# A change to a kernel

A Trainium2 kernel in raw Bass. Each change is traced through the code before it is run; then its result is given, and at the end why.

## The inputs

From the reference program:

~~~python
D_MODEL = 1024
BATCH = 1
SEQ = 256
DEPTH = 2
GRID_W = 64
CTX_LEN = 256
NA_HEAD_DIM = 64
NA_HEADS = (D_MODEL // 2) // NA_HEAD_DIM
NA_WIDTH = NA_HEADS * NA_HEAD_DIM
NA_KH = 8
NA_KW = 16
ML_HEAD_DIM = 128
ML_HEADS = (D_MODEL // 2) // ML_HEAD_DIM
ML_WIDTH = ML_HEADS * ML_HEAD_DIM
ML_CHUNK = 128
ML_GATE_CAP = 15.0
AB_IN_WIDTH = 3 * NA_WIDTH + 4 * ML_WIDTH + 4 * ML_HEADS
RW_HEAD_DIM = 64
RW_HEADS = D_MODEL // RW_HEAD_DIM
RW_DECAY_LORA = 64
RW_AAA_LORA = 64
RW_GATE_LORA = 160
RW_GN_EPS = 64e-5
D_FF = 4 * D_MODEL
ROPE_BASE = 10000.0
NORM_EPS = 1e-6
DEPTH_2 = 1
CHUNK = 64
CONV_K = 4
GDN_HEADS = D_MODEL // 128
GDN_DK = 128
GDN_DV = 128
GDN_QK = GDN_HEADS * GDN_DK
GDN_V = GDN_HEADS * GDN_DV
GDN_CONV_CH = 2 * GDN_QK + GDN_V
SSD_P = 64
SSD_HEADS = D_MODEL // SSD_P
SSD_G = 2
SSD_N = 128
SSD_INNER = SSD_HEADS * SSD_P
SSD_BC = SSD_G * SSD_N
SSD_CONV_CH = SSD_INNER + 2 * SSD_BC
MIX_WIDTH = GDN_V + SSD_INNER
N_EXPERTS = 32
TOP_K = 4
D_FF_2 = D_MODEL
def setup_inputs(seed=0):
    out = dict(first_inputs(seed))
    for name, value in second_inputs(seed + 1).items():
        if name != "x":
            out[name + "_2"] = value
    return out
def setup_inputs(seed=0):
    import zlib
    import numpy as np
    out = dict(_drawn_inputs(seed))
    spreads = {}
    factors = {'na_q_norm': 8.0,
     'na_k_norm': 8.0,
     'na_rpb': 8.0,
     'ml_head_norm': 3.933,
     'rw_w1': 8.0,
     'rw_w2': 8.0,
     'rw_a0': 3.806,
     'rw_lnx_w': 3.173,
     'rw_lnx_b': 6.42,
     'norm2_g_2': 3.041,
     'ssd_d_2': 8.0}
    for name, (base, spread) in spreads.items():
        noise = np.random.default_rng([zlib.crc32(name.encode()), seed]).standard_normal(out[name].shape)
        drawn = base * np.exp(spread * noise) if base else spread * noise
        out[name] = jnp.asarray(drawn.astype(out[name].dtype))
    for name, factor in factors.items():
        out[name] = (out[name] * factor).astype(out[name].dtype)
    return out
~~~

## The kernel

This version passes the check below. Parts that the changes do not touch are left out, as marked.

~~~python
import math
from contextlib import ExitStack
import numpy as np
import concourse.bass as bass
from concourse import mybir
F32 = mybir.dt.float32
U32 = mybir.dt.uint32
I32 = mybir.dt.int32
BF16 = mybir.dt.bfloat16
F32R = mybir.dt.float32r
ALU = mybir.AluOpType
ACT = mybir.ActivationFunctionType
AX = mybir.AxisListType
P = 128
D = 1024
# ... lines 16 to 21 left out
SLOTS = 3
SLOT = KT * 512
NA_H, NA_D = 8, 64
# ... lines 25 to 28 left out
RW_H, RW_D = 16, 64
# ... lines 30 to 36 left out
N_EXP, TOP_K = 32, 4
SWI_ALPHA, SWI_LIMIT = 1.702, 7.0
LEVELS = 7
# ... lines 40 to 60 left out
CH = 64
C2_ID, C2_LOS, C2_UPS, C2_LO, C2_UP = range(5)
C2_LVL = 5
HALF_LEVELS = LEVELS - 1
# ... lines 65 to 69 left out
    for level in range(HALF_LEVELS):
# ... lines 71 to 121 left out
    def link(self, ins):
        self.mark(ins)
        self.wait()
# ... lines 125 to 127 left out
class Ring:
    def __init__(self, nc):
        self.nc = nc
        self.buf = nc.alloc_sbuf_tensor("ring", [P, SLOTS, SLOT], F32)
        self.rounded = rounded_alias(nc, self.buf)
        self.loaded = [nc.alloc_semaphore(f"ring_loaded_{i}") for i in range(SLOTS)]
        self.gemm_done = nc.alloc_semaphore("gemm_done")
        self.plan, self.after = [], []
# ... lines 136 to 155 left out
    def take(self, pe):
        i = self.used
        pe.wait_ge(self.loaded[i % SLOTS], 16 * (i // SLOTS + 1))
        self.used += 1
        return self.view(i)
# ... lines 161 to 176 left out
def rep(ap, n, at=1):
    x = ap.unsqueeze(at)
    shape = list(x.shape)
    shape[at] = n
    return x.to_broadcast(shape)
# ... lines 182 to 206 left out
    def take(self, pe, k):
        pe.wait_ge(self.s_low, k + 1)
        return self.parts(k)
# ... lines 210 to 229 left out
        banks = ph.ps("bank", [P, 8, 512])
# ... lines 231 to 303 left out
        self.row = ph.sb("mod_row", [P, 2, 512])
# ... lines 305 to 317 left out
    def copy(self, act, n):
        act.wait_ge(self.ring.gemm_done, self.done0 + n + 1)
        if n >= 2:
            act.wait_ge(self.s_mod, n - 1)
        self.g.nc.scalar.copy(self.row[:, n % 2, :], self.pr[:, n % 2, :]).then_inc(self.s_row, 1)
# ... lines 323 to 419 left out
def norm_T(g, name, tiles, dst, scale, shift, gain=None, off=0, fetch=None, modulate=None, lead=2, tokens=None):
# ... lines 421 to 513 left out
def turn(g, name, jobs, after=None):
# ... lines 515 to 562 left out
        banks = ph.ps("bank", [P, 8, 512])
# ... lines 564 to 664 left out
def ab_prepare(g, pa, pb, rows, rope, gates, bm, win, rpb_cols, window, const, modulate):
    nc, ring = g.nc, g.ring
    with Phase(g, "abprep") as ph:
# ... lines 668 to 672 left out
        s_ms, s_rt, s_g, s_t = ph.sem("mean"), ph.sem("root"), ph.sem("gates"), ph.sem("tanh")
# ... lines 674 to 770 left out
def attention(g, proj, qT, kT, catT, bm):
    nc = g.nc
    scale = NA_D ** -0.5
    KINDS = ((2,), (3,), (0, 1))
    units = [(p, q) for p in range(NA_H // 2) for q in range(3)]
    N = len(units)
    with Phase(g, "attn") as ph:
# ... lines 778 to 781 left out
        S = ph.ps("scores", [P, 3, 2, 512])
        O = ph.ps("outT", [P, 2, 512])
        s_s, s_mx, s_e, s_r, s_dg, s_t = (ph.sem(n) for n in ("scores", "max", "exp", "inverse_sum", "diagonal", "turned"))
# ... lines 785 to 791 left out
        with nc.Block() as block:
            @block.vector
            def _(dve):
                ch = Chain(dve, own)
                v = nc.vector
                def top(u):
# ... lines 798 to 800 left out
                    if q < 2:
                        lat = S[:, u % 3, :, 256:512]
# ... lines 803 to 842 left out
            def _(act):
                def exps(u):
                    p, q = units[u]
                    act.wait_ge(s_mx, u + 1)
                    if u >= 2:
                        act.wait_ge(s_t, u - 1)
                    w = 512 // len(KINDS[q])
                    for a in range(2):
                        for k in range(len(KINDS[q])):
                            j = a * len(KINDS[q]) + k
                            sl = slice(w * k, w * k + w)
                            ins = nc.scalar.activation(pr[:, u % 2, a, sl], S[:, u % 3, a, sl], ACT.Exp,
                                                       bias=st[:, u % 3, 1, j:j + 1], scale=scale,
                                                       accum_out=st[:, u % 3, 2, j:j + 1])
                    ins.then_inc(s_e, 1)
# ... lines 858 to 966 left out
def mlstm(g, proj, qT, kT, rowo, colg, sel, head_row, hs, back):
# ... lines 968 to 981 left out
    with Phase(g, "mlstm") as ph:
# ... lines 983 to 1003 left out
        with nc.Block() as block:
            @block.vector
            def _(dve):
# ... lines 1007 to 1012 left out
                def diagonal(u):
# ... lines 1014 to 1017 left out
                    for s in range(TT):
                        ins = v.tensor_scalar(w_of(u, s, slice(s * P, s * P + P)), gb[:, d, s * P:(s + 1) * P], colg[:, s, 2 * d, h:h + 1], 0.0,
                                              ALU.add, ALU.min)
                    ins.then_inc(s_dg, 1)
                def product(u):
# ... lines 1023 to 1025 left out
                    for s in range(TT):
                        dve.wait_ge(s_raw, TT * h + (s + 1 if s < 2 else TT))
                        for cols in runs(used[d][s]):
                            w = w_of(u, s, cols)
                            ins = v.tensor_tensor(w, raw_of(s, cols), w, ALU.mult)
                    ins.then_inc(s_w, 1)
# ... lines 1032 to 1074 left out
            def _(act):
# ... lines 1076 to 1080 left out
                def exps(u):
                    h, d = units[u]
                    act.wait_ge(s_dg, u + 1)
                    nc.scalar.activation(diag_of(u), diag_of(u), ACT.Exp).then_inc(s_dx, 1)
                    for s in range(TT):
                        for cols in runs([t for t in used[d][s] if t != s]):
                            ins = nc.scalar.activation(w_of(u, s, cols), gb[:, d, cols], ACT.Exp,
                                                       bias=colg[:, s, 2 * d, h:h + 1])
                    ins.then_inc(s_x, 1)
# ... lines 1090 to 1192 left out
def rw_project(g, mu, krow, lw, bias_rows, scr, low_w, low_a, sg0, sg1, b16, pick, s_st, stage):
# ... lines 1194 to 1197 left out
    N = len(units)
    chunk_end = [sum((u[0], u[1]) <= (p, c) for u in units) for p in range(3) for c in range(2)]
    KK_UNITS = 2 * TT
    with Phase(g, "rwproj") as ph:
# ... lines 1202 to 1212 left out
        banks = ph.ps("bank", [P, BANKS, 512])
# ... lines 1214 to 1227 left out
        with nc.Block() as block:
# ... lines 1229 to 1353 left out
            def _(dve):
                ch = Chain(dve, own)
                v = nc.vector
                def mix(m):
                    p, t = mixes[m]
                    col = PROJ[p][1]
                    for kt in range(KT):
                        ins = v.scalar_tensor_tensor(out=xs[:, kt, tok(t)], in0=xx[:, kt, tok(t)], scalar=mu[:, col, kt:kt + 1],
                                                     in1=g.xT[:, kt, tok(t)], op0=ALU.mult, op1=ALU.add)
                    ins.then_inc(s_mix, 1)
# ... lines 1364 to 1368 left out
                def sums(u):
                    dve.wait_ge(s_sq, u + 1)
                    v.tensor_reduce(ss[:, 0, 8 * u:8 * u + 8], heads8(sq[:, 0:512]), AX.X, ALU.add).then_inc(s_ss, 1)
# ... lines 1372 to 1427 left out
DECAY = math.exp(-0.5)
def rw_chunks(g, scr, low_w, low_a, w2, a2, ctab, b16, pick, rows, y, coef, tables, s_stored):
    nc = g.nc
    M8 = KT
    with Phase(g, "rwkv") as ph:
        ldk = ph.sb("loaded", [P, 3, D])
        K_, KK_, R_ = range(3)
        vs = [g.x[:, b, :] for b in range(2)]
        at = [ph.sb(f"A{b}", [P, D]) for b in range(2)]
        bt = [ph.sb(f"B{b}", [P, D]) for b in range(2)]
        kt_ = [ph.sb(f"K{b}", [P, D]) for b in range(2)]
        rt = g.tmp
        tr = g.xT[:, :, :].rearrange("p a b -> p (a b)").rearrange("p (q a b) -> p q a b", q=4, a=M8)
        st = [ph.sb(f"state{b}", [P, M8, CH]) for b in range(3)]
        pc = [ph.sb(f"chunk_decay{b}", [P, M8, 2]) for b in range(2)]
        L, X, Y, T, Lo, MT, RB, RK = ([ph.sb(f"{n}{l}", [P, M8, CH]) for l in range(2)]
                                      for n in ("L", "X", "Y", "T", "Lo", "mat_KA", "mat_BR", "mat_KR"))
        banks = [ph.ps(f"lane{l}", [P, 4, 512]) for l in range(2)]
        n = lambda x: ph.sem(x)
        two = lambda x: [ph.sem(f"{x}{l}") for l in range(2)]
        s_ldk, s_ldv, s_til = n("k_loaded"), n("v_loaded"), n("tilde")
        s_wl, s_al, s_tot, s_cum = n("w_logits"), n("a_logits"), n("totals"), n("cum")
        s_sw, s_sa, s_pc, s_ei, s_at, s_ea = n("w"), n("a"), n("chunk_decay"), n("exp_in"), n("cum_before"), n("exp_a")
# ... lines 1451 to 1458 stand in the diff
        steps = [(0, t) for t in (0, 1, 2, 3)] + [(1, t) for t in (1, 0, 3, 2)]
        N = len(steps)
        lat = lambda i: steps[i][1] >= 2
        last_of_dir = lambda i: i % 4 == 3
        order = lambda i: (0, 1) if steps[i][0] == 0 else (1, 0)
        cs = lambda c: slice(CH * c, CH * c + CH)
        lanes = lambda tile: tile.rearrange("p (m l c) -> p m l c", l=2, c=CH)
        small = lambda b: ctab[:, b * CH:(b + 1) * CH]
        wide = lambda b: ctab[:, N_SMALL * CH + b * P:N_SMALL * CH + (b + 1) * P]
        chunk_of = ctab[:, N_SMALL * CH + 2 * P:N_SMALL * CH + 2 * P + 2]
# ... lines 1469 to 1478 stand in the diff
            def _(sync):
                for i, (d, t) in enumerate(steps):
                    if i:
                        sync.wait_ge(s_til, i)
                    for q, name in enumerate(("k", "kk", "r")):
                        if i == 0:
                            continue
                        if name == "r" and not lat(i):
# ... lines 1487 to 1490 left out
                        sync.dma_start(ldk[:, q, :], scr[name][t - (2 if name == "r" else 0)]).then_inc(s_ldk, 16)
                    if i >= 2:
                        sync.wait_ge(s_g[1], i - 1)
                    if i >= 2 and lat(i - 2):
                        sync.wait_ge(s_y0[1], sum(lat(j) for j in range(i - 1)))
# ... lines 1496 to 1500 left out
            def _(pool):
# ... lines 1502 to 1504 left out
                for i, (d, t) in enumerate(steps):
                    masks = [(m, l) for m in (RB, RK) for l in range(2)] if lat(i) else []
                    incl = small(C2_UP if d == 0 else C2_LO)
                    for k in range(1, HALF_LEVELS):
                        for l in range(2):
                            take(s_l[l] if k == 1 else s_t[l])
                            v.tensor_tensor(Lo[l][:, :, :], L[l][:, :, :],
                                            rep(small(C2_LVL + HALF_LEVELS * d + k), M8), ALU.mult).then_inc(s_lo[l], 1)
# ... lines 1513 to 1519 left out
            def _(pe):
# ... lines 1521 to 1555 left out
                def products(i):
                    A, B, K, R = range(4)
                    jobs = ((A, B, 0, s_pl), (K, A, 3, s_pm), (B, R, 1, s_prb), (K, R, 2, s_prk))
                    for lhs, rh, q, s in jobs[:4 if lat(i) else 2]:
                        for m in range(M8):
                            for l, c in QUADS:
                                mm = nc.tensor.matmul(banks[l][cs(c), q, m * CH:m * CH + CH], tr[cs(l), lhs, m, cs(c)],
                                                      tr[cs(l), rh, m, cs(c)], start=True, stop=True)
                                if m == M8 - 1 and c != l:
                                    mm.then_inc(s[l], 1)
                def first_level(i, l):
                    take(s_x0[l])
                    take(s_l[l])
                    if lat(i):
                        take(s_rb[l])
# ... lines 1571 to 1606 stand in the diff
                            mm = nc.tensor.matmul(banks[l][cs(c), 3, m * CH:m * CH + CH], MT[l][cs(c), m, :],
                                                  lanes(vs[i % 2])[cs(c), m, l, :], start=True, stop=True)
                    mm.then_inc(s_mv[l], 1)
                def solve(i, l):
# ... lines 1611 to 1623 stand in the diff
                    b, k, v = (lanes(x) for x in (bt[i % 2][:, :], kt_[i % 2][:, :], vs[i % 2]))
                    w = lanes(at[i % 2][:, :])
                    for l in range(2):
                        take(s_wc[l])
                    for m in range(M8):
                        for c, l in QUADS:
                            mm = nc.tensor.matmul(banks[c][cs(l), 1, m * CH:m * CH + CH], w[cs(c), m, l, :], b[cs(c), m, l, :],
# ... lines 1631 to 1704 left out
                for i in range(N):
                    nxt = i + 1 < N
# ... lines 1707 to 1748 left out
                        turn_in(i + 1, q)
                    if nxt:
                        turned(i + 1, nq - 2, nq)
                    if lat(i):
                        for l in range(2):
                            take(s_yo[l])
# ... lines 1755 to 1761 stand in the diff
                        take(s)
                        nc.scalar.activation(dst[i % 2][:, j * 512:j * 512 + 512], banks[j][:, 3, :], ACT.Sigmoid).then_inc(done, 1)
                def decay(i):
                    take(s_tot)
                    nc.scalar.activation(pc[i % 2][:, :, :], banks[0][:, 3, 0:16].rearrange("p (a b) -> p a b", b=2),
                                         ACT.Exp, scale=-DECAY).then_inc(s_pc, 1)
                def exps(i):
# ... lines 1769 to 1780 stand in the diff
                        nc.scalar.copy(tr[:, q, 4:8, :], banks[1][:, (3, 0)[q % 2], :].rearrange("p (a b) -> p a b", a=4))\
                            .then_inc(s_tra, 1)
                def copy(dst, src, ready, done):
                    take(ready)
                    nc.scalar.copy(dst, heads(src)).then_inc(done, 1)
                for name in ("w2", "a2", "masks"):
                    tables[name].issue(act)
                act.dma_start(ldk[:, K_, :], scr["k"][steps[0][1]]).then_inc(s_ldk, 16)
                act.dma_start(ldk[:, KK_, :], scr["kk"][steps[0][1]]).then_inc(s_ldk, 16)
# ... lines 1790 to 1795 left out
                exps(0)
                exp_a(0)
                turned(0, 0, 4 if lat(0) else 3)
                for i in range(N):
                    nxt = i + 1 < N
                    if lat(i):
                        for l in range(2):
                            copy(RB[l][:, :, :], banks[l][:, 1, :], s_prb[l], s_rb[l])
# ... lines 1804 to 1830 stand in the diff
                        copy(lanes(at[i % 2][:, :])[:, :, l, :], banks[l][:, 0, :], s_w[l], s_wc[l])
                    for c in range(2):
                        copy(T[c][:, :, :], banks[c][:, 3, :], s_g[c], s_gc[c])
                    if nxt:
                        turned(i + 1, 0, 4 if lat(i + 1) else 3)
            @block.vector
            def _(dve):
                ch, take = Chain(dve, own), Take(dve)
                v = nc.vector
                def mix_k(i):
                    k = kt_[i % 2][:, :]
                    take(s_sa, 2)
                    take(s_ldk, 16 * (3 if lat(i) else 2))
                    if i == 0:
                        tables["ka"].wait(dve)
                        tables["masks"].wait(dve)
                    ch.link(v.scalar_tensor_tensor(out=k, in0=bt[i % 2][:, :], scalar=-1.0, in1=rows["ka"],
# ... lines 1848 to 1859 stand in the diff
                    for j in range(2):
                        take(s_ei, 2 if lat(i) else 1)
                        sl = slice(j * 512, j * 512 + 512)
                        ch.mark(v.tensor_tensor(at[i % 2][:, sl], banks[j][:, 3, :], at[i % 2][:, sl], ALU.subtract))
                    ch.wait()
                    v.sem_inc(s_at, 1)
                def scale(i):
                    e_a, e_i, e_r = (tr[:, q, :, :].rearrange("p a b -> p (a b)") for q in range(3))
                    a, b, k = at[i % 2][:, :], bt[i % 2][:, :], kt_[i % 2][:, :]
                    ch.mark(v.tensor_tensor(b, b, e_i, ALU.mult))
                    ch.mark(v.tensor_tensor(k, k, e_i, ALU.mult))
                    if lat(i):
                        ch.mark(v.tensor_tensor(rt[:, :], ldk[:, R_, :], e_r, ALU.mult))
                    take(s_ea)
                    ch.mark(v.scalar_tensor_tensor(out=a, in0=e_a, scalar=-1.0, in1=ldk[:, KK_, :], op0=ALU.mult, op1=ALU.mult))
                    ch.wait()
                    v.sem_inc(s_til, 1)
                def turned(i, first, last):
                    for q in range(first, last):
                        take(s_tr, 2)
                        v.tensor_copy(tr[:, q, 0:4, :], banks[0][:, (3, 0)[q % 2], :].rearrange("p (a b) -> p a b", a=4))\
                            .then_inc(s_trd, 1)
                def chain(i, j):
                    c = order(i)[j]
                    new = st[(2 * i + j + 1) % 3][:, :, :]
                    take(s_ch)
                    take(s_gc[c])
# ... lines 1887 to 1894 stand in the diff
                for i, (d, t) in enumerate(steps):
                    nxt = i + 1 < N
                    if i % 4 == 0:
                        v.memset(st[(2 * i) % 3][:, :, :], 0.0).then_inc(s_s, 1)
                    strict_lo, strict_up = (C2_LOS, C2_UPS) if d == 0 else (C2_UPS, C2_LOS)
                    level0 = small(C2_LVL + HALF_LEVELS * d)
                    for l in range(2):
                        take(s_pl[l])
                        ch.link(v.tensor_tensor(Lo[l][:, :, :], heads(banks[l][:, 0, :]), rep(level0, M8), ALU.mult))
                        v.tensor_tensor(T[l][:, :, :], Lo[l][:, :, :], rep(small(C2_ID), M8), ALU.add).then_inc(s_x0[l], 1)
                        take(s_x0[l])
                        v.tensor_tensor(L[l][:, :, :], heads(banks[l][:, 0, :]), rep(small(strict_lo), M8), ALU.mult)\
                            .then_inc(s_l[l], 1)
                    for l in range(2):
# ... lines 1909 to 1937 stand in the diff
                    for c in order(i):
# ... lines 1939 to 1944 stand in the diff
                            v.tensor_tensor(Lo[c][:, :, :], heads(banks[c][:, 0, :]), tr[:, 3, :, cs(c)], ALU.add)\
                                .then_inc(s_qtc[c], 1)
                    chain(i, 0)
                    if nxt:
                        turned(i + 1, 0, 1)
# ... lines 1950 to 1964 left out
def rw_readout(g, y, coef, v, rows, sg0, sg1, g2a, g2b, out, modulate):
    nc = g.nc
    with Phase(g, "rwread") as ph:
# ... lines 1968 to 1972 left out
        with nc.Block() as block:
# ... lines 1974 to 1996 left out
            def _(dve):
                ch = Chain(dve, own)
                m.zero(dve)
                heads = lambda a: a.rearrange("p (h d) -> p h d", h=RW_H)
# ... lines 2001 to 2012 left out
                for t in range(2):
# ... lines 2014 to 2022 left out
                    for j in range(2):
                        dve.wait_ge(s_mm, 2 * t + j + 1)
                        sl = slice(j * 512, j * 512 + 512)
# ... lines 2026 to 2028 left out
def gd_conv(g, feat, taps, bias, x_high, x_low):
# ... lines 2030 to 2033 left out
    with Phase(g, "gdconv") as ph:
# ... lines 2035 to 2040 left out
        banks = ph.ps("bank", [P, 5, 512])
# ... lines 2042 to 2054 left out
        with nc.Block() as block:
# ... lines 2056 to 2135 left out
            def _(dve):
                ch = Chain(dve, own)
                def scale(n):
                    dve.wait_ge(s_sp, n + 1)
                    if n == 0:
                        dve.wait_ge(s_out, NH)
                    v = feat[:, 2 * n:2 * n + 2, :]
                    nc.vector.scalar_tensor_tensor(out=v, in0=v, scalar=P ** -0.5 if 2 * n < GD_H else 1.0,
                                                   in1=spread[:, n % 2, :].rearrange("p (a b) -> p a b", a=2),
                                                   op0=ALU.mult, op1=ALU.mult).then_inc(s_unit, 1)
                for k in range(DEPTH):
                    weights.low(dve, k)
                for f in range(F):
# ... lines 2149 to 2153 left out
                    for j in range(1, 4):
                        ins = nc.vector.scalar_tensor_tensor(out=a, in0=pad[:, f % 4, j:j + 256],
# ... lines 2156 to 2159 left out
                        else:
                            ins.then_inc(s_acc, 1)
# ... lines 2162 to 2174 left out
def gd_gates(g, p2, rows, beta, dt, ga, cums):
    nc = g.nc
    with Phase(g, "gdgates") as ph:
# ... lines 2178 to 2182 left out
        with nc.Block() as block:
# ... lines 2184 to 2204 left out
            def _(act):
                act.wait_ge(s_z, 1)
                nc.scalar.activation(az[:, :, :], az[:, :, :], ACT.Exp, scale=-1.0).then_inc(s_a, 1)
# ... lines 2208 to 2210 left out
                nc.scalar.activation(ea[:, :], rows[:, 24:48], ACT.Exp).then_inc(s_a, 1)
# ... lines 2212 to 2220 left out
def gd_chunks(g, feat, ktok, vtok, beta, ga, cums, og, table):
    nc = g.nc
    with Phase(g, "gdn") as ph:
        M8 = GD_H
# ... lines 2225 to 2230 left out
        L, X, Y, T, Lo = ([ph.sb(f"{n}{i}", [P, M8, CH]) for i in range(2)] for n in ("L", "X", "Y", "T", "Lo"))
        us = [ph.sb(f"U{l}", [P, 4, P]) for l in range(2)]
        st = [g.tmp[:, 512 * l:512 * l + 512].rearrange("p (h c) -> p h c", h=4) for l in range(2)]
        ex = ph.sb("exps", [P, 3, 2, 8])
# ... lines 2235 to 2240 left out
        banks = [ph.ps(f"lane{l}", [P, 4, 512]) for l in range(2)]
        own, s_c, s_ce = ph.sem("chain"), ph.sem("cols"), ph.sem("cols_exp")
        two = lambda x: [ph.sem(f"{x}{l}") for l in range(2)]
        s_wide, s_gb, s_dif, s_pos, s_expL, s_neg, s_expT = (two(x) for x in ("wide", "gb", "dif", "pos", "expL", "neg", "expT"))
        s_row, s_mL, s_mT, s_L, s_M, s_rhs = (two(x) for x in ("rowmask", "decL", "decT", "L", "M", "rhs"))
        s_l0, s_x0, s_lo, s_t, s_tc, s_yr, s_yc, s_xr, s_xc = (two(x) for x in (
            "L0", "X0", "level", "T", "T_copied", "Y_ready", "Y_copied", "X_ready", "X_copied"))
        s_join, s_joinc, s_off, s_full, s_zero = two("join"), two("join_copied"), two("off"), two("full"), ph.sem("zeroed")
# ... lines 2249 to 2251 left out
        cs = lambda c: slice(CH * c, CH * c + CH)
        other = lambda m, c: cs(c if m % 2 == 0 else 1 - c)
        place = lambda m: 4 * (1 - m % 2) + m // 2
        T_of = lambda i, m: T[i][:, 4 * (m % 2) + m // 2, :]
        Y_of = lambda i, m: Y[i][:, place(m), :]
        t_bank = lambda i, m: banks[i][:, m % 2, 64 * (m // 2):64 * (m // 2) + 64]
        y_bank = lambda i, m: banks[i][:, 1 - m % 2, 256 + 64 * (m // 2):320 + 64 * (m // 2)]
        pair = lambda tile: tile.rearrange("p (q a) c -> p q (a c)", q=2)
        cells = [(i, l) for i in range(2) for l in range(2)]
        with nc.Block() as block:
# ... lines 2262 to 2266 left out
            def _(dve):
# ... lines 2268 to 2293 left out
                def start(i):
                    for l in range(2):
                        take(s_L[l])
                    v.tensor_tensor(Lo[i][:, :, :], L[i][:, :, :], rep(levels[:, 0, :], M8), ALU.mult).then_inc(s_l0[i], 1)
                    take(s_l0[i])
                    v.tensor_tensor(T[i][:, :, :], Lo[i][:, :, :], rep(ident[:, :], M8), ALU.add).then_inc(s_x0[i], 1)
# ... lines 2300 to 2329 left out
                for k in range(HALF_LEVELS):
                    for i in range(2):
                        take(s_yr[i])
                        if k:
                            v.tensor_tensor(pair(Y[i][:, :, :]), banks[i][:, 0:2, 256:512], pair(Y[i][:, :, :]), ALU.add)\
                                .then_inc(s_yc[i], 1)
                        else:
                            take(s_xc[i])
                            take.n[s_xc[i].name] += HALF_LEVELS - 1
                            v.tensor_copy(pair(Y[i][:, :, :]), banks[i][:, 0:2, 256:512]).then_inc(s_yc[i], 1)
                for i in range(2):
                    take(s_yc[i], HALF_LEVELS)
                    for c in range(2):
                        v.tensor_copy(Yf[i][cs(c), :, cs(c)], Y[i][cs(c), :, :]).then_inc(s_full[i], 1)
                for i in range(2):
                    take(s_off[i])
                    v.tensor_copy(Yf[i][cs(0), :, cs(1)].rearrange("p (q a) c -> p q a c", q=2),
                                  banks[i][cs(0), 0:2, 256:512].rearrange("p q (a c) -> p q a c", c=CH)).then_inc(s_full[i], 1)
# ... lines 2348 to 2371 left out
            def _(pool):
# ... lines 2373 to 2393 left out
                for k in range(1, HALF_LEVELS):
                    for i in range(2):
                        take(s_yr[i] if k == 1 else s_t[i])
                        v.tensor_tensor(Lo[i][:, :, :], L[i][:, :, :], rep(levels[:, k, :], M8), ALU.mult).then_inc(s_lo[i], 1)
            @block.scalar
            def _(act):
                take = Take(act)
                def decays(i, l):
# ... lines 2402 to 2406 left out
                    nc.scalar.activation(decL[l], decL[l], ACT.Exp, scale=-1.0).then_inc(s_expL[l], 1)
                    nc.scalar.activation(decT[i][l], dif[l], ACT.Relu, scale=-1.0).then_inc(s_neg[l], 1)
                    take(s_neg[l])
                    nc.scalar.activation(decT[i][l], decT[i][l], ACT.Exp, scale=-1.0).then_inc(s_expT[l], 1)
                take(s_c, 2)
                nc.scalar.activation(ex[:, 0, :, :], cums[:, 0:2, 0:8], ACT.Exp).then_inc(s_ce, 1)
                nc.scalar.activation(ex[:, 1, :, :], ex[:, 1, :, :], ACT.Exp).then_inc(s_ce, 1)
                for i, l in cells:
                    decays(i, l)
                for i in range(2):
                    take(s_yr[i])
                    for q in range(2):
                        ins = nc.scalar.copy(X[i][:, :, :].rearrange("p (a q) c -> p a q c", q=2)[:, :, q, :],
                                             banks[i][:, 1 + q, 0:256].rearrange("p (a c) -> p a c", c=CH))
                    ins.then_inc(s_xc[i], 1)
                for k in range(1, HALF_LEVELS):
                    for i in range(2):
                        take(s_t[i])
                        nc.scalar.copy(pair(T[i][:, :, :]), banks[i][:, 0:2, 0:256]).then_inc(s_tc[i], 1)
                    for i in range(2):
                        take(s_xr[i])
                        nc.scalar.copy(X[i][:, :, :], banks[i][:, 2, :].rearrange("p (m c) -> p m c", m=M8)).then_inc(s_xc[i], 1)
                for i in range(2):
                    take(s_join[i])
                    for q in range(2):
                        nc.scalar.copy(T[i][cs(q), 4 * q:4 * q + 4, :],
                                       banks[i][cs(q), q, 0:256].rearrange("p (a c) -> p a c", c=CH)).then_inc(s_joinc[i], 1)
# ... lines 2434 to 2734 left out
        banks = ph.ps("bank", [P, 4, 512])
# ... lines 2736 to 2762 left out
def router(g, rw, rb, iota, bdown, acc, rank, topg, XgT, table, S, gsel):
    nc = g.nc
    with Phase(g, "router") as ph:
# ... lines 2766 to 2782 left out
        two = ph.sb("over_two_items", [N_EXP, P])
# ... lines 2784 to 2786 left out
        pt = ph.ps("small", [P, 2, 512])
        pb = ph.ps("wide", [P, 4, 512])
        s_ld, s_l, s_t, s_e, s_g, s_gt, s_gc, s_b, own = (ph.sem(x) for x in (
# ... lines 2790 to 2953 left out
def experts(g, w_gu, w_down, b_gu, XgT, table, y_dram):
    nc, ring = g.nc, g.ring
    base = ring.used
    U, V, C = GU_UNITS, DN_UNITS, 256
    assert SLOTS == 3 and ring.issued == base + SLOTS
    with Phase(g, "experts") as ph:
# ... lines 2960 to 2974 left out
        s_t, s_tc, s_y, s_st, s_end = (ph.sem(x) for x in ("turned", "turned_copied", "y", "stored", "end"))
        def unit(u):
            if u < 2 * SLOTS:
                flat = ring.buf[:, (base + u // 2) % SLOTS, (u % 2) * 2048:(u % 2) * 2048 + 2048]
            elif u < U:
                flat = g.xT[:, :, :].rearrange("p a b -> p (a b)")[:, (u - 6) * 2048:(u - 5) * 2048]
# ... lines 2981 to 3228 left out
def layer0(g, a, ident, const, x_in):
# ... lines 3230 to 3232 left out
    with ExitStack() as outer:
        osb = lambda n, s, dt=F32: outer.enter_context(nc.sbuf_tensor(n, s, dt))
        pb = osb("projB", [P, TT, 2064])
        gates = osb("gates", [P, TT, 16])
        small = osb("small", [P, 16 + 64 + 64])
# ... lines 3238 to 3278 left out
    with ExitStack() as outer:
        osb = lambda n, s, dt=F32: outer.enter_context(nc.sbuf_tensor(n, s, dt))
# ... lines 3281 to 3287 left out
def layer1(g, a):
# ... lines 3289 to 3292 left out
    with ExitStack() as outer:
        osb = lambda n, s, dt=F32: outer.enter_context(nc.sbuf_tensor(n, s, dt))
# ... lines 3295 to 3349 left out
def block2(g, a, out):
    nc = g.nc
    mod = lambda j, t: g.mods[0][:, 8 * j:8 * j + 8, 0]
    with ExitStack() as outer:
        osb = lambda n, s, dt=F32: outer.enter_context(nc.sbuf_tensor(n, s, dt))
        gains = osb("gains", [P, 2, KT])
        with ExitStack() as mid:
            msb = lambda n, s, dt=F32: mid.enter_context(nc.sbuf_tensor(n, s, dt))
# ... lines 3358 to 3420 left out
def program(nc, a, out, parts=(0, 1, 2), x_out=None):
# ... lines 3422 to 3425 left out
    g.xT = nc.alloc_sbuf_tensor("xT", [P, KT, 512], F32)
    g.xT_low = rounded_alias(nc, g.xT)
    g.tmp = nc.alloc_sbuf_tensor("tmp", [P, D], F32)
# ... lines 3429 to 3524 left out
~~~

## The check

Each version is built for the chip and then run in the instruction-level simulator with its race detector on. The run must end, and the outputs must be finite and agree with the reference within bounds. A version can fail by a data race, a semaphore race, a deadlock, NaN or inf, wrong values, a read of memory that it has not written, or a refusal by the build. The simulator fills memory that was never written with NaN and refuses most reads of bytes that still belong to an earlier tile.

## Change 1, to the kernel above

~~~diff
--- before.py
+++ after.py
@@ -1451,8 +1451,8 @@
         s_tr, s_trd, s_tra = n("turned"), n("turned_by_v"), n("turned_by_a")
         s_pl, s_pm, s_prb, s_prk = two("prod_L"), two("prod_M"), two("prod_RB"), two("prod_RK")
         s_x0, s_l, s_m, s_rb, s_rk, s_mask = two("X0"), two("L"), two("M"), two("RB"), two("RK"), n("masked")
-        s_lo, s_t, s_tc, s_yr, s_yc, s_xr, s_xc = (two("level"), two("T"), two("T_copied"), two("Y_ready"),
-                                                  two("Y_copied"), two("X_ready"), two("X_copied"))
+        s_lo, s_t, s_tc, s_yr, s_yc, s_xc = (two("level"), two("T"), two("T_copied"), two("Y_ready"),
+                                                  two("Y_copied"), two("X_copied"))
         s_mv, s_mvc, s_w, s_wc, s_u, s_uc = two("MV"), two("MV_copied"), two("W"), two("W_copied"), two("U"), two("U_copied")
         s_pt, s_ptc, s_g, s_gc, s_qt, s_qtc = two("PT"), two("PT_copied"), two("G"), two("G_copied"), two("QT"), two("QT_copied")
         s_ch, s_s, s_y0, s_y, s_yo, own = n("chain"), n("state"), two("y_local"), two("y"), two("y_out"), n("v_chain")
@@ -1469,10 +1469,22 @@
         heads = lambda ap: ap.rearrange("p (m c) -> p m c", m=M8)
         QUADS = ((0, 0), (1, 1), (0, 1), (1, 0))
         other = lambda m, c: cs(c if m % 2 == 0 else 1 - c)
-        T_of = lambda l, m: T[l][:, 4 * (m % 2) + m // 2, :]
-        Y_of = lambda l, m: Y[l][:, 4 * (1 - m % 2) + m // 2, :]
-        t_bank = lambda l, m: banks[l][:, m % 2, 64 * (m // 2):64 * (m // 2) + 64]
-        y_bank = lambda l, m: banks[l][:, 1 - m % 2, 256 + 64 * (m // 2):320 + 64 * (m // 2)]
+        odd = lambda k, m: m % 2 if k % 2 else (m // 2) % 2
+        nth = lambda k, m: m // 2 if k % 2 else 2 * (m // 4) + m % 2
+        cross = lambda k, m: odd(k, m) ^ odd(k + 1, m) if k else m % 2
+        at_level = lambda k, m, c: cs(c ^ odd(k, m))
+        T_of = lambda k, l, m: T[l][:, 4 * odd(k, m) + nth(k, m), :]
+        Y_of = lambda k, l, m: Y[l][:, 4 * (1 - odd(k, m)) + nth(k, m), :]
+        X_of = lambda k, l, m: X[l][:, 4 * (1 - cross(k - 1, m)) + m // 2, :]
+        flat = lambda l: banks[l][:, :, :].rearrange("p a b -> p (a b)")
+        t_bank = lambda k, l, m: flat(l)[:, 512 * odd(k, m) + 64 * nth(k, m):512 * odd(k, m) + 64 * nth(k, m) + 64]
+        y_at = lambda k, m: 256 + 512 * (2 - odd(k, m)) + 64 * nth(k, m)
+        y_bank = lambda k, l, m: flat(l)[:, y_at(k, m):y_at(k, m) + 64]
+        x_at = lambda k, m: 256 + 768 * (1 - cross(k, m)) + 64 * (m // 2)
+        x_bank = lambda k, l, m: flat(l)[:, x_at(k, m):x_at(k, m) + 64]
+        x_both = lambda l: flat(l)[:, 256:1792].rearrange("p (q s) -> p q s", q=2)[:, :, 0:256]
+        quarters = lambda tile: tile.rearrange("p (q a) c -> p q a c", q=2)
+        in_turn = lambda f: [m for two in zip([m for m in range(M8) if not f(m)], [m for m in range(M8) if f(m)]) for m in two]
         pair = lambda tile: tile.rearrange("p (q a) c -> p q (a c)", q=2)
         with nc.Block() as block:
             @block.sync
@@ -1571,36 +1583,36 @@
                         take(s_rk[l])
                     for m in range(M8):
                         for c in range(2):
-                            mm = nc.tensor.matmul(y_bank(l, m)[cs(c), :], T[l][cs(c), m, :], small(C2_ID)[cs(c), :],
+                            mm = nc.tensor.matmul(y_bank(0, l, m)[cs(c), :], T[l][cs(c), m, :], small(C2_ID)[cs(c), :],
                                                   start=True, stop=True)
                     for q in range(2):
                         for c in range(2):
                             z = T[l][cs(c), :, :].rearrange("p (a q) c -> p a q c", q=2)[:, :, q, :]
-                            mm = nc.tensor.matmul(banks[l][other(q, c), 1 + q, 0:256], small(C2_ID)[cs(c), :], z,
+                            mm = nc.tensor.matmul(x_both(l)[cs(c ^ q), 1 - q, :], small(C2_ID)[cs(c), :], z,
                                                   start=True, stop=True)
                     mm.then_inc(s_yr[l], 1)
                 def level_t(k, l):
                     take(s_lo[l])
+                    take(s_xc[l])
                     take(s_yc[l])
-                    for m in range(M8):
+                    for m in in_turn(lambda m: odd(k, m)):
                         for c in range(2):
-                            mm = nc.tensor.matmul(t_bank(l, m)[other(m, c), :], Lo[l][cs(c), m, :],
-                                                  Y_of(l, m)[cs(c), :], start=True, stop=True)
+                            mm = nc.tensor.matmul(t_bank(k, l, m)[at_level(k, m, c), :], Lo[l][cs(c), m, :],
+                                                  Y_of(k - 1, l, m)[cs(c), :], start=True, stop=True)
                     mm.then_inc(s_t[l], 1)
                 def level_yx(k, l):
                     take(s_tc[l])
-                    take(s_xc[l])
-                    for m in range(M8):
-                        for c in range(2):
-                            mm = nc.tensor.matmul(y_bank(l, m)[cs(c), :], X[l][other(m, c), m, :],
-                                                  T_of(l, m)[other(m, c), :], start=True, stop=True)
+                    for m in in_turn(lambda m: odd(k, m)):
+                        for row in range(2):
+                            c = row ^ odd(k, m)
+                            mm = nc.tensor.matmul(y_bank(k, l, m)[cs(c), :], X_of(k, l, m)[cs(row), :],
+                                                  T_of(k, l, m)[cs(row), :], start=True, stop=True)
+                    if k < HALF_LEVELS - 1:
+                        for m in in_turn(lambda m: cross(k, m)):
+                            for row in range(2):
+                                mm = nc.tensor.matmul(x_bank(k, l, m)[cs(row ^ cross(k, m)), :], T_of(k, l, m)[cs(row), :],
+                                                      X_of(k, l, m)[cs(row), :], start=True, stop=True)
                     mm.then_inc(s_yr[l], 1)
-                    if k < HALF_LEVELS - 1:
-                        for m in range(M8):
-                            for c in range(2):
-                                mm = nc.tensor.matmul(banks[l][other(m, c), 2, m * CH:m * CH + CH], T_of(l, m)[other(m, c), :],
-                                                      X[l][other(m, c), m, :], start=True, stop=True)
-                        mm.then_inc(s_xr[l], 1)
                 def mask_times_v(i, l):
                     for m in range(M8):
                         for c in range(2):
@@ -1611,13 +1623,13 @@
                     take(s_yc[l])
                     for m in range(M8):
                         for c in range(2):
-                            mm = nc.tensor.matmul(banks[l][cs(c), 0, m * CH:m * CH + CH], Y_of(l, m)[cs(c), :],
+                            mm = nc.tensor.matmul(banks[l][cs(c), 0, m * CH:m * CH + CH], Y_of(HALF_LEVELS - 1, l, m)[cs(c), :],
                                                   lanes(at[i % 2][:, :])[cs(c), m, l, :], start=True, stop=True)
                     mm.then_inc(s_w[l], 1)
                     take(s_mvc[l])
                     for m in range(M8):
                         for c in range(2):
-                            mm = nc.tensor.matmul(banks[l][cs(c), 2, m * CH:m * CH + CH], Y_of(l, m)[cs(c), :],
+                            mm = nc.tensor.matmul(banks[l][cs(c), 2, m * CH:m * CH + CH], Y_of(HALF_LEVELS - 1, l, m)[cs(c), :],
                                                   L[l][cs(c), m, :], start=True, stop=True)
                     mm.then_inc(s_u[l], 1)
                 def carry(i):
@@ -1755,7 +1767,7 @@
             @block.scalar
             def _(act):
                 take = Take(act)
-                flat = lambda q: tr[:, q, :, :].rearrange("p a b -> p (a b)")
+                exp_of = lambda q: tr[:, q, :, :].rearrange("p a b -> p (a b)")
                 def sigmoid(i, which):
                     dst, s, done = ((at, s_wl, s_sw), (bt, s_al, s_sa))[which]
                     for j in range(2):
@@ -1769,12 +1781,12 @@
                     for j in range(2):
                         take(s_cum)
                         sl = slice(j * 512, j * 512 + 512)
-                        nc.scalar.activation(flat(1)[:, sl], banks[j][:, 3, :], ACT.Exp, scale=DECAY).then_inc(s_ei, 1)
+                        nc.scalar.activation(exp_of(1)[:, sl], banks[j][:, 3, :], ACT.Exp, scale=DECAY).then_inc(s_ei, 1)
                         if lat(i):
-                            nc.scalar.activation(flat(2)[:, sl], banks[j][:, 3, :], ACT.Exp, scale=-DECAY).then_inc(s_ei, 1)
+                            nc.scalar.activation(exp_of(2)[:, sl], banks[j][:, 3, :], ACT.Exp, scale=-DECAY).then_inc(s_ei, 1)
                 def exp_a(i):
                     take(s_at)
-                    nc.scalar.activation(flat(0), at[i % 2][:, :], ACT.Exp, scale=-DECAY).then_inc(s_ea, 1)
+                    nc.scalar.activation(exp_of(0), at[i % 2][:, :], ACT.Exp, scale=-DECAY).then_inc(s_ea, 1)
                 def turned(i, first, last):
                     for q in range(first, last):
                         take(s_tr, 2)
@@ -1804,27 +1816,24 @@
                             copy(RK[l][:, :, :], banks[l][:, 2, :], s_prk[l], s_rk[l])
                     for l in range(2):
                         take(s_yr[l])
-                        for q in range(2):
-                            ins = nc.scalar.copy(X[l][:, :, :].rearrange("p (a q) c -> p a q c", q=2)[:, :, q, :],
-                                                 banks[l][:, 1 + q, 0:256].rearrange("p (a c) -> p a c", c=CH))
-                        ins.then_inc(s_xc[l], 1)
-                        take.n[s_yr[l].name] += HALF_LEVELS - 1
+                        nc.scalar.copy(pair(X[l][:, :, :]), x_both(l)).then_inc(s_xc[l], 1)
                     if nxt:
                         sigmoid(i + 1, 0)
                     for k in range(1, HALF_LEVELS):
-                        for l in range(2):
-                            take(s_t[l])
-                            nc.scalar.copy(pair(T[l][:, :, :]), banks[l][:, 0:2, 0:256]).then_inc(s_tc[l], 1)
                         if nxt:
                             if k == 1:
                                 sigmoid(i + 1, 1)
-                            if k == 3:
-                                exps(i + 1)
-                        if nxt:
                             if k == 2:
                                 decay(i + 1)
                             if k == 3:
+                                exps(i + 1)
+                            if k == 4:
                                 exp_a(i + 1)
+                        for l in range(2):
+                            take(s_yr[l])
+                            nc.scalar.copy(pair(Y[l][:, :, :]), banks[l][:, 1:3, 256:512]).then_inc(s_yc[l], 1)
+                            if k < HALF_LEVELS - 1:
+                                nc.scalar.copy(pair(X[l][:, :, :]), x_both(l)).then_inc(s_xc[l], 1)
                     for l in range(2):
                         copy(L[l][:, :, :], banks[l][:, 3, :], s_mv[l], s_mvc[l])
                     for l in range(2):
@@ -1848,12 +1857,14 @@
                                                    op0=ALU.add, op1=ALU.mult))
                     ch.link(v.scalar_tensor_tensor(out=k, in0=k, scalar=1.0, in1=ldk[:, K_, :],
                                                    op0=ALU.add, op1=ALU.mult))
+                def mix_b(i):
                     ch.link(v.tensor_tensor(bt[i % 2][:, :], bt[i % 2][:, :], ldk[:, KK_, :], ALU.mult))
+                def bonus_first(i):
+                    ch.link(v.tensor_tensor(rt[:, :], ldk[:, R_, :], kt_[i % 2][:, :], ALU.mult))
                 def bonus(i):
                     d, t = steps[i]
                     if i == 2:
                         tables["rk"].wait(dve)
-                    ch.link(v.tensor_tensor(rt[:, :], ldk[:, R_, :], kt_[i % 2][:, :], ALU.mult))
                     ch.link(v.tensor_tensor(rt[:, :], rt[:, :], rows["rk"], ALU.mult))
                     ch.link(v.tensor_reduce(coef[:, d, t - 2, :], rt[:, :].rearrange("p (h d) -> p h d", h=RW_H), AX.X, ALU.add))
                 def before(i):
@@ -1887,8 +1898,7 @@
                     ch.link(v.tensor_tensor(new, heads(banks[c][:, 1, :]), T[c][:, :, :], ALU.add))
                     v.tensor_tensor(new, new, rep(pc[i % 2][:, :, c], CH, 2), ALU.mult).then_inc(s_s, 1)
                 mix_k(0)
-                if lat(0):
-                    bonus(0)
+                mix_b(0)
                 before(0)
                 scale(0)
                 turned(0, 0, 4 if lat(0) else 3)
@@ -1909,29 +1919,27 @@
                         take(s_pm[l])
                         v.tensor_tensor(MT[l][:, :, :], heads(banks[l][:, 3, :]), rep(small(strict_up), M8), ALU.mult)\
                             .then_inc(s_m[l], 1)
-                    for k in range(HALF_LEVELS):
+                    for l in range(2):
+                        take(s_xc[l])
+                        take.n[s_xc[l].name] += HALF_LEVELS - 2
+                        v.tensor_copy(pair(Y[l][:, :, :]), banks[l][:, 1:3, 256:512]).then_inc(s_yc[l], 1)
+                    for k in range(1, HALF_LEVELS):
                         for l in range(2):
-                            take(s_yr[l])
-                            if k:
-                                v.tensor_tensor(pair(Y[l][:, :, :]), banks[l][:, 0:2, 256:512], pair(Y[l][:, :, :]), ALU.add)\
-                                    .then_inc(s_yc[l], 1)
-                                if k < HALF_LEVELS - 1:
-                                    take(s_xr[l])
-                                    v.tensor_tensor(X[l][:, :, :], heads(banks[l][:, 2, :]), X[l][:, :, :], ALU.add)\
-                                        .then_inc(s_xc[l], 1)
-                            else:
-                                take(s_xc[l])
-                                take.n[s_xc[l].name] += HALF_LEVELS - 2
-                                v.tensor_copy(pair(Y[l][:, :, :]), banks[l][:, 0:2, 256:512]).then_inc(s_yc[l], 1)
+                            take(s_t[l])
+                            v.tensor_tensor(quarters(T[l][:, :, :]),
+                                            banks[l][:, 0:2, 0:256].rearrange("p q (a c) -> p q a c", c=CH),
+                                            rep(rep(small(C2_ID), 4), 2), ALU.add).then_inc(s_tc[l], 1)
                         if nxt:
                             if k == 1:
                                 mix_k(i + 1)
-                            if k == 2 and lat(i + 1):
-                                bonus(i + 1)
+                            if k == 2:
+                                mix_b(i + 1)
                             if k == 3:
                                 before(i + 1)
-                            if k == 4:
-                                scale(i + 1)
+                            if k == 4 and lat(i + 1):
+                                bonus_first(i + 1)
+                    if nxt and lat(i + 1):
+                        bonus(i + 1)
                     for l in range(2):
                         take(s_u[l])
                         v.tensor_copy(L[l][:, :, :], heads(banks[l][:, 2, :])).then_inc(s_uc[l], 1)
@@ -1939,6 +1947,8 @@
                         take(s_pt[c])
                         v.tensor_tensor(X[c][:, :, :], heads(banks[c][:, 1, :]), rep(small(C2_ID), M8), ALU.add)\
                             .then_inc(s_ptc[c], 1)
+                    if nxt:
+                        scale(i + 1)
                     if lat(i):
                         for c in order(i):
                             take(s_qt[c])
~~~

### Trace

1. Hunks in order.
 - Semaphores: `s_xr` is dropped.
 - Helpers: `odd`, `nth`, `cross`, `at_level`, `X_of`, `flat`, `x_both`, `quarters` and `in_turn` are new. `T_of`, `Y_of`, `t_bank` and `y_bank` gain a level argument.
 - PE `first_level`, `level_t`, `level_yx`: new banks and halves. `take(s_xc[l])` moves to `level_t`, and one `s_yr` covers Y and X.
 - PE `solve`: uses `Y_of(HALF_LEVELS - 1, ...)`.
 - ACT: `flat` becomes `exp_of`. ACT now copies Y and X at each level and no longer T; `decay`, `exps` and `exp_a` are re-slotted.
 - DVE: writes T plus identity; `mix_b` and `bonus_first` are split off; `scale(i + 1)` moves behind the `s_pt` reads.

2. Algebra. The old update was Y += XᵀT and X += TᵀX, with T = LoᵀY and X = Yᵀ (level 0 makes Y the transpose of T, and X a copy of it). The new one stores T' = I + T and forms XᵀT' = Y + YT and T'ᵀX = X + TᵀX. These are identical, provided the identity sits on both halves. `small(C2_ID)[cs(c), :]` already serves as the identity for either half.

3. Y indices. HALF_LEVELS is 6. At k=0, m=2: odd=1, nth=0, and `y_at`=256+512=768, which is bank 1 column 256. `banks[l][:, 1:3, 256:512]` puts bank 1 in slots 0–3, and `Y_of` gives slot 0. For m=5: odd=0, nth=3, `y_at`=1472, bank 2 column 448, slot 7; `Y_of` gives 4+3=7. At k=5, m=3: odd=1, nth=1, column 832, bank 1 column 320, slot 1; `Y_of` agrees. `level_t(k)` reads `Y_of(k - 1)` and `solve` reads level 5, the last copied.

4. X indices. `x_both` covers flat 256:512 (bank 0) and 1024:1280 (bank 2, columns 0:256). `first_level` sends q=0 to index 1, straight, and q=1 to index 0, crossed. `X_of(1, l, 3)` has cross(0)=1, slot 1, and z at q=1, a=1 lands there. For k≥1 cross is m%2 xor (m//2)%2: m=0,3,4,7 have 0 and m=1,2,5,6 have 1, so `m // 2` stays unique in each group. On halves, chunk c sits at c^odd(k); x output goes to row^cross = c^odd(k+1), which the next level reads. At k=0 it sits at c^(m%2) = c^odd(1). T is written at c^odd(k) and read at the same row, and Y returns to cs(c). All agree.

5. Could two row tiles write one bank and quadrant together? The Trainium skill's PSUM page makes that a collision.
 - `level_yx`: bank 1 takes only odd=1, crossed; bank 2 takes Y odd=0 straight and X cross=0 straight; bank 0 takes X cross=1, crossed.
 - `level_t`: bank 0 straight, bank 1 crossed.
 Bank 0 changes sense between `level_t` and `level_yx`, but `take(s_tc[l])` stands between them, and `s_xc` plus `s_yc` stand on the way back. `first_level` writes bank 1 straight, and `level_t(1)` then waits on both copies. In `solve`, W is straight in bank 0 after `s_yc`; the last crossed write there, at k=4, was waited out by `level_t(5)`. No pair remains open.

6. ACT against DVE on one bank. At level 0 ACT reads banks 0 and 2, and DVE reads 1 and 2 only after `take(s_xc[l])`. At k≥1 ACT reads Y and X itself. DVE reads banks 0 and 1 after `s_t`, which PE raises after taking both copies. PE returns to the lane's banks 0–2 only after `s_tc`. Serial on each lane.

7. Counts per step and lane. `s_yr`: 1+5=6; ACT takes 1+5, and the old skip of 5 is removed. `s_xc`: 1+4=5; PE takes 5 in `level_t` k=1..5, DVE takes 1 and skips 4. `s_yc`: DVE 1 plus ACT 5=6; PE takes 5 plus 1 in `solve`. `s_tc`: 5 and 5. `s_t`: five increments as before; DVE takes five. Two engines raise `s_yc`, but ACT's first increment follows PE's wait on DVE's, so no wait can be met by the wrong one.

8. Overwrites. T(k) is written after `s_t(k)`. Matmuls complete in program order on PE, so `level_yx(k-1)` has finished reading. X and Y are rewritten after `s_yr`, attached to the last matmul of the pass; at k=5 `mm` is the last Y matmul. The DVE write of X at `s_ptc` follows PE, which took the fifth `s_xc`.

9. Bank 3 sharing. `mask_times_v` begins without a take. Does PE still know `before(i + 1)` has read bank 3? Formerly the ACT T copy at k=4 followed `exp_a`. Now `s_tc` at k=4 comes from DVE after `before` at k=3, whose `ch.wait()` completes it; that closes the same point. `decay` at k=2 and `sigmoid(i + 1, 1)` at k=1 precede the ACT `s_yc` that `level_t(3)` and `level_t(2)` take. Whether `a_logits` waits for `sigmoid(i + 1, 0)` by name is in left-out lines.

10. Deadlock through re-slotted work. ACT `exps` at k=3 needs cum before `level_t(4)`; `before` needs only `exps`; `exp_a` at k=4 needs `before`. No cycle among printed lines, although PE's insertion points are left out. `scale(i + 1)` now follows `s_u` and `s_pt`. PE's `turn_in` for q=0 feeds a copy from bank 3, which also holds G until `s_gc`, so that transpose belongs after PT and G. `s_til` for sync only gates loads of a later step, and `mix_k(i + 1)` needs scale(i), finished in the previous trip.

11. Data of the moved DVE work. `mix_b` overwrites bt after the linked `mix_k` has read it. `bonus_first` and `bonus` finish with rt before `scale` rewrites it. `lat(0)` is false, so the dropped prologue bonus was dead. `scale` reads tr 0–2, which only `turned`, after `s_til`, overwrites.

12. Operands. The T write is [P,2,4,64] on every side, three free dimensions, with one PSUM input. `rep(rep(small(C2_ID), 4), 2)` gives [P,4,64], then [P,2,4,64]. Fp32 access is aligned, and each matmul output stays inside one bank: `x_both` halves are 256 wide and start at 256 and at 1024. `in_turn` zips groups of 4 and 4, so all eight m appear. No printed use of `s_xr` or the old ACT `flat` remains.

13. Weighing. No certain fault emerged. The riskiest new access is ACT's Y/X copy from banks 0–2 beside PE's next `level_t`; `take(s_xc[l])` with `take(s_yc[l])` closes it. The residual risk is PE's unprinted placement of logits and `s_til`. The forecast is a pass.

Verdict before the run: it passes the check (chance of passing: 85 in 100).

### Result

The version passed the check. It also gave the right result on a Trainium2 chip.

## Why change 1 passed

A near version failed with a data race:

~~~text
PsumBankConflict: PSUM bank conflict (core 0): Activation READ(rwkv_psum_lane0) and the earlier DVE READ(rwkv_psum_lane0) both use PSUM bank 2, partitions 0-31, and nothing orders them: the earlier instruction is DVE instruction #975 and engine Activation is only synchronized with DVE instructions through #969.
Prior Instruction I-17162 : DVE TensorCopy wait:S[rwkv_Y_ready0]>=1 out=[dt.float32@rwkv_Y0_set:[[512, 128], [1, 512]]] in=[dt.float32@rwkv_psum_lane0_set+768:[[2048, 128], [512, 2], [1, 256]]]  update:S[rwkv_Y_copied0]++1
[cut]
~~~

From that version to this one (the hunks that bear on the fault; 6 others are left out):

~~~diff
--- before.py
+++ after.py
@@ -1923,6 +1921,6 @@
                             .then_inc(s_m[l], 1)
                     for l in range(2):
-                        take(s_yr[l])
-                        take.n[s_yr[l].name] += HALF_LEVELS - 1
+                        take(s_xc[l])
+                        take.n[s_xc[l].name] += HALF_LEVELS - 2
                         v.tensor_copy(pair(Y[l][:, :, :]), banks[l][:, 1:3, 256:512]).then_inc(s_yc[l], 1)
                     for k in range(1, HALF_LEVELS):
~~~

The easiest place to break is the level-0 evacuation. `x_both(l)` spans flat 256:512 and 1024:1280, so ACT reads banks 0 and 2. DVE's first Y copy, `banks[l][:, 1:3, 256:512]`, reads banks 1 and 2. The columns differ, but bank 2 and its partitions are shared.

In this version ACT's copy ends in `.then_inc(s_xc[l], 1)` and DVE starts with `take(s_xc[l])`, so the reads are serial. The skip of `HALF_LEVELS - 2`, 4, matches the four later X copies.

The near version had DVE `take(s_yr[l])` there. ACT waits on that same semaphore, so one PE increment released both reads. The message shows DVE's side of it: the DVE TensorCopy from offset +768 waits `rwkv_Y_ready0>=1` and conflicts with an Activation read on bank 2. The ACT instruction is cut; it is likely the level-0 X copy.

The rule comes from the message, and the Trainium skill's PSUM page agrees: two engines on one bank and quadrant collide, reads against reads included, even at disjoint columns. The kernel before the change also took `s_xc` before DVE's first Y copy.

From k=1 on, ACT alone copies Y and X, in queue order, and `level_t` takes both `s_xc` and `s_yc` before PE writes those banks again; after k=5, where only Y is copied, `solve` takes `s_yc`.

The trace in hindsight. Step 6 decided it: DVE reads banks 1 and 2 "only after `take(s_xc[l])`", exactly what the near version lacked. Step 13 ranked a different access, the copies beside `level_t`, as riskiest.

Step 1, "copies Y and X at each level": ACT copies Y at k=1..5 and X at levels 0 to 4; DVE copies Y at level 0.

Step 11, "which only `turned`, after `s_til`, overwrites": `exps` writes `tr` 1 and, for a latent step, 2, and `exp_a` writes 0. The next such writes wait for `s_cum` and `s_at`.

The bank and semaphore counts in steps 3, 4 and 7 recount correctly. Steps 9 and 10 leaned on PE lines left out; the pass settles their doubts about the logits and the moved `scale` for the simulator, and the chip's output was right.

To carry over. When a change repacks PSUM so that two engines evacuate parts of one bank and quadrant, check that a semaphore orders those reads with each other, since a shared producer semaphore does not and disjoint columns do not help.
